# A change to a kernel

A Trainium2 kernel in raw Bass. Each change is traced through the code before it is run; then its result is given, and at the end why.

## The inputs

From the reference program:

~~~python
D_MODEL = 1024
BATCH = 1
SEQ = 512
DEPTH = 1
DEC_BATCH = 8
DEC_SEQ = 1
PAST_LEN = 2048
PAGE_SIZE = 128
M_HEADS = 4
M_HEAD_DIM = 128
M_WIDTH = M_HEADS * M_HEAD_DIM
M_CONV = 4
M_CHUNK = 64
A_HEADS = 8
A_KV_HEADS = 2
A_HEAD_DIM = 64
A_WIDTH = A_HEADS * A_HEAD_DIM
A_GROUP = A_HEADS // A_KV_HEADS
A_SCALE = A_HEAD_DIM ** -0.5
CMP_STRIDE = 16
CMP_BLOCK = 2 * CMP_STRIDE
CMP_HIDDEN = A_HEAD_DIM
SEL_BLOCK = 64
N_SEL = 16
WINDOW = 512
Q_BLOCK = 128
R_HEADS = 8
R_HEAD_DIM = 64
R_WIDTH = R_HEADS * R_HEAD_DIM
R_DECAY_RANK = 64
R_A_RANK = 64
R_GATE_RANK = 128
R_COLS = 3 * R_WIDTH + R_DECAY_RANK + R_A_RANK + R_GATE_RANK
LN_X_EPS = 64e-5
D_FF = ((-(-8 * D_MODEL // 3)) + 255) // 256 * 256
IN_SPLITS = (2 * M_WIDTH, M_WIDTH, M_WIDTH, 2 * M_HEADS,
             A_WIDTH, 6 * A_KV_HEADS * A_HEAD_DIM, 3 * A_HEADS,
             R_COLS, 3 * D_MODEL)
IN_COLS = sum(IN_SPLITS)
RMS_EPS = 1e-6
NEG = -1e30
FORCE = 1e9
~~~

The reference program's inputs, by name, type and shape:

~~~text
x_prompt: float32 [1, 512, 1024]
x_sample: float32 [8, 1, 1024]
cache_cmp_k: float32 [1, 160, 128, 2, 64]
cache_cmp_v: float32 [1, 160, 128, 2, 64]
cache_slc_k: float32 [1, 160, 128, 2, 64]
cache_slc_v: float32 [1, 160, 128, 2, 64]
cache_win_k: float32 [1, 8, 512, 2, 64]
cache_win_v: float32 [1, 8, 512, 2, 64]
state_mlstm_conv: float32 [1, 8, 3, 1024]
state_mlstm_C: float32 [1, 8, 4, 128, 128]
state_mlstm_n: float32 [1, 8, 4, 128]
state_mlstm_m: float32 [1, 8, 4]
state_rwkv_shift: float32 [1, 8, 1, 1792]
state_rwkv: float32 [1, 8, 8, 64, 64]
page_table: int32 [8, 16]
norm1_g: float32 [1, 1024]
w_in: float32 [1, 1024, 8224]
mlstm_if_bias: float32 [1, 2, 4]
mlstm_conv_w: float32 [1, 4, 1024]
mlstm_conv_b: float32 [1, 1024]
nsa_cmp_pe: float32 [1, 2, 32, 64]
nsa_cmp_w1: float32 [1, 2, 2048, 64]
nsa_cmp_w2: float32 [1, 2, 64, 64]
rwkv_mu: float32 [1, 1792]
rwkv_w0: float32 [1, 512]
rwkv_w2: float32 [1, 64, 512]
rwkv_a0: float32 [1, 512]
rwkv_a2: float32 [1, 64, 512]
rwkv_g2: float32 [1, 128, 512]
rwkv_k_k: float32 [1, 512]
rwkv_k_a: float32 [1, 512]
rwkv_r_k: float32 [1, 8, 64]
rwkv_ln_g: float32 [1, 512]
rwkv_ln_b: float32 [1, 512]
w_branch_m: float32 [1, 512, 1024]
w_branch_a: float32 [1, 512, 1024]
w_branch_r: float32 [1, 512, 1024]
w_out: float32 [1, 1024, 1024]
norm2_g: float32 [1, 1024]
w_gate_up: float32 [1, 1024, 5632]
w_down: float32 [1, 2816, 1024]
final_norm_g: float32 [1024]
~~~

## The kernel

This version passes the check below. Parts that the changes do not touch are left out, as marked.

~~~python
from contextlib import ExitStack
import concourse.bass as bass
from concourse import mybir
import numpy as np
F32 = mybir.dt.float32
I32 = mybir.dt.int32
ALU = mybir.AluOpType
ACT = mybir.ActivationFunctionType
AX = mybir.AxisListType
D, T, NS = 1024, 512, 8
TOK = T + NS
HALF = TOK // 2
# ... lines 13 to 56 left out
    at, cols, out = 0, {}, []
# ... lines 58 to 86 left out
    def step(self, engine, *name):
        return self._add(engine + "_steps", name, 1)
# ... lines 89 to 92 left out
    def so_far(self, engine):
        return self.sem(engine + "_steps"), self.count[engine + "_steps"]
# ... lines 95 to 97 left out
    def at(self, *name):
        key, value = self.known[name] if self.known else ("pe_steps", 1)
        return self.sem(key), value
def v3(ap, a):
    return ap.rearrange("p (a n) -> p a n", a=a)
def build(nc, io, known, phases):
    ctx = ExitStack()
    with ctx:
        counts = Counts(nc, ctx, known)
        sem, step, tile_done, moved, so_far, at = (counts.sem, counts.step, counts.tile_done, counts.moved,
                                                   counts.so_far, counts.at)
# ... lines 109 to 112 left out
        PS = ctx.enter_context(nc.psum_tensor("PS", [128, 8, 512], F32))
# ... lines 114 to 119 left out
        arena = sb("arena", 37900)
# ... lines 121 to 136 left out
        id128 = C("ident")
# ... lines 138 to 177 left out
        def bones(pe, src, names, which="bones"):
# ... lines 179 to 239 left out
                norm_dve(v, "norm1", X0, XN, "g1")
            def pool(p):
                p.dma_start(region(0, KT * TOK), io["x"]).then_inc(*moved("x"))
                p.dma_start(cn[:, :], io["cn"]).then_inc(*moved("cn"))
                p.dma_start(prm[:, :], io["prm"]).then_inc(*moved("prm"))
        a = 0
        def take(n):
            nonlocal a
            a += n
            return region(a - n, n)
        mixed = take(14 * TOK)
        raw = take(14 * (TOK + 1))
        LWr, AAr, KKr, TMPr = take(4 * TOK), take(4 * TOK), take(4 * TOK), take(4 * TOK)
        Gr, BNr = take(4 * TOK), take(4 * TOK)
        AT_KH = a
        KHr, CUMr = take(4 * T), take(4 * T)
        rows = take(3 * 4 * T)
        small_r = take(600)
        MX = tiles(mixed, 14)
        RC = tiles(raw, 14)
        shift = small_r[:, 0:112].rearrange("p (t b) -> p t b", t=14)
        WS = small_r[:, 112:144].rearrange("p (t b) -> p t b", t=4)
        GL = small_r[:, 144:176].rearrange("p (t c) -> p t c", t=4)
        R_, K_, V_ = MX[:, 0:4, :], MX[:, 4:8, :], MX[:, 8:12, :]
        LW, AA, KK, TMP, G, BN = (tiles(r, 4) for r in (LWr, AAr, KKr, TMPr, Gr, BNr))
        lora = region(0, 1536)
        w2a2 = rows[:, 0:512]
        g2w = rows[:, 512:1024]
        AR = raw[:, 0:4096].rearrange("p (t c k n) -> p t c k n", t=4, c=NC_, k=2)
        BH = tiles(raw[:, 4096:6144], 4)
        KH, CUM = tiles(KHr, 4), tiles(CUMr, 4)
        CUMc = CUMr.rearrange("p (t c n) -> p t c n", t=4, c=NC_)
        ROW = {n: rows[:, i * 2048:(i + 1) * 2048].rearrange("p (c t n) -> p c t n", c=NC_, t=4) for i, n in enumerate("vbk")}
        big = region(14 * TOK + 14 * (TOK + 1), 8192)
        MB = big[:, 0:4096].rearrange("p (c t k n) -> p c t k n", c=NC_, t=4, k=2)
        MK = big[:, 4096:8192].rearrange("p (c t k n) -> p c t k n", c=NC_, t=4, k=2)
        MTt, TTt, Tt = (mixed[:, i * 2048:(i + 1) * 2048].rearrange("p (g n) -> p g n", g=32) for i in range(3))
        Wt = CUMr.rearrange("p (g n) -> p g n", g=32)
        OFF = MB[:, :, :, 0, :].rearrange("p c t n -> p (c t) n")
        Ssr, SAr, SBr = rows[:, 0:2048], rows[:, 2048:4096], rows[:, 4096:6144]
        XU = small_r
        def sview(ap):
            return ap.rearrange("p (b t n) -> p b t n", b=NS, t=4)
        def per_bt(ap):
            return ap.rearrange("p t b -> p b t").unsqueeze(3).broadcast_to([128, NS, 4, 64])
        ST = [sb(f"rwkv_state{i}", 256) for i in range(2)]
        XS, US = sb("rwkv_x", 256), sb("rwkv_u", 256)
        def q4(ap):
            return v3(ap, 4)
        BANKS4 = [PS[:, 0:4, :], PS[:, 4:8, :]]
        def b4(ap):
            return v3(ap, 4)
        def sc(x, t):
            return x[:, :, T:TOK]
        MOr = raw[:, 4096:4096 + 4 * TOK]
        MO = tiles(MOr, 4)
        QKR = tiles(region(0, 8 * (T + 3)), 8)
        SFULL = region(6144, 8 * NS * 4).rearrange("p (t b j) -> p t b j", t=8, b=NS)
        EARLY_QK = 7
        def qk_evac(t, bank):
            nc.scalar.copy(QKR[:, t, 3:3 + HALF], PS[:, 2 * bank, 0:HALF]).then_inc(*step("act"))
            nc.scalar.copy(QKR[:, t, 3 + HALF:3 + T], PS[:, 2 * bank + 1, 0:T - HALF]).then_inc(*step("act"))
            nc.scalar.copy(SFULL[:, t, :, 3], PS[:, 2 * bank + 1, T - HALF:HALF]).then_inc(*step("act", "qk_evac", t))
        convst = region(6144 + 8 * NS * 4, 192).rearrange("p (t b j) -> p t b j", t=8, b=NS)
        qkr = region(AT_KH, 8 * TOK)
        QK = tiles(qkr, 8)
        def convolve(v, t):
            v.wait_ge(*at("qk_evac", t))
            cw = [col("cw", t * 4 + j) for j in range(4)]
            nc.vector.tensor_scalar(QK[:, t, 0:T], QKR[:, t, 0:T], cw[0], col("cb", t), ALU.mult, ALU.add).then_inc(*step("dve"))
            nc.vector.tensor_scalar(QK[:, t, T:TOK], SFULL[:, t, :, 0], cw[0], col("cb", t), ALU.mult, ALU.add).then_inc(*step("dve"))
            v.wait_ge(*so_far("dve"))
            for j in range(1, 4):
# ... lines 313 to 318 stand in the diff
        class Rwkv:
            def pe(pe):
                for t in range(1, 14):
                    if t >= 3:
                        pe.wait_ge(*at("raw", t - 3))
                    product(pe, start["rwkv"] + t, t % 3, XN)
                for t in (11, 12, 13):
                    pe.wait_ge(*at("raw", t))
                pe.wait_ge(*at("kk_squares"))
                bones(pe, TMP, ("kk_sums",))
                pe.wait_ge(*at("lora"))
                pe.wait_ge(*at("tanh"))
                pe.wait_ge(*at("siggd"))
                for j in range(12):
                    kind, t = j // 4, j % 4
                    if j == 0:
                        pe.wait_ge(*at("kk_max"))
                    if j >= 4:
                        pe.wait_ge(*at("lora_out", j - 4))
                    rows_ = (slice(0, 64), slice(64, 128), slice(0, 128))[kind]
                    w = (w2a2, w2a2, g2w)[kind]
                    src = MX[:, 12 + kind // 2, :]
                    for half in range(2):
                        ins = nc.tensor.matmul(PS[:, 2 * t + half, 0:HALF], w[rows_, t * 128:(t + 1) * 128],
                                               src[rows_, half * HALF:(half + 1) * HALF], start=True, stop=True)
                    ins.then_inc(*step("pe", "lora_ps", j))
                pe.wait_ge(*at("lora_out", 11))
                pe.wait_ge(*at("bonus_terms"))
                bones(pe, TMP, ("bonus_sums",))
                pe.wait_ge(*at("s_sa_terms"))
                for i in range(4):
                    ins = nc.tensor.matmul(PS[:, i, :], C("bones"), SAr[:, i * 512:(i + 1) * 512], start=True, stop=True)
                ins.then_inc(*step("pe", "s_sa"))
                pe.wait_ge(*at("s_v_terms"))
                for i in range(4):
                    ins = nc.tensor.matmul(PS[:, 4 + i, :], C("bones"), SBr[:, i * 512:(i + 1) * 512], start=True, stop=True)
                ins.then_inc(*step("pe", "s_v"))
                pe.wait_ge(*at("s_state"))
                for b in range(NS):
                    for t in range(4):
                        for h in range(2):
                            q = slice(64 * h, 64 * h + 64)
                            ins = nc.tensor.matmul(PS[q, 0, t * 8 + b:t * 8 + b + 1], sview(Ssr)[q, b, t, :],
                                                   R_[q, t, T + b:T + b + 1], start=True, stop=True)
                ins.then_inc(*step("pe", "s_y"))
                for i, src in enumerate((V_, BH, KH)):
                    if i == 1:
                        pe.wait_ge(*at("bk_hat"))
                    for c in range(NC_):
                        n = i * NC_ + c
                        bank = 1 + n // 2 % 4
                        if n % 2 == 0 and n >= 8:
                            pe.wait_ge(*at("row", n // 2 - 4))
                        for t in range(4):
                            for h in range(2):
                                q = slice(64 * h, 64 * h + 64)
                                ins = nc.tensor.matmul(PS[q, bank, (n % 2) * 256 + t * 64:(n % 2) * 256 + t * 64 + 64],
                                                       src[q, t, c * CH:(c + 1) * CH], C("id2")[q, :], start=True, stop=True)
                        if n % 2:
                            ins.then_inc(*step("pe", "row_ps", n // 2))
                pe.wait_ge(*at("hats"))
                pe.wait_ge(*at("row", 10))
                pe.wait_ge(*at("row", 11))
                for c in range(NC_):
                    o = 4 * (c % 2)
                    if c >= 2:
                        pe.wait_ge(*at("chunk_m", c - 2))
                    for t in range(4):
                        for h in range(2):
                            q = slice(64 * h, 64 * h + 64)
                            ar = AR[q, t, c, :, :].rearrange("p k n -> p (k n)")
                            cc = slice(c * CH, (c + 1) * CH)
                            nc.tensor.matmul(PS[q, o, t * 128:(t + 1) * 128], BH[q, t, cc], ar, start=True, stop=True)
# ... lines 392 to 429 left out
                for c in range(NC_):
                    pe.wait_ge(*at("st", c))
# ... lines 432 to 439 left out
                    if c < EARLY_QK:
# ... lines 441 to 449 left out
                    if c < EARLY_QK:
# ... lines 451 to 471 left out
                pe.wait_ge(*at("st", NC_))
# ... lines 473 to 478 left out
                        pe.wait_ge(*at("m_evac", n - 3))
                    product(pe, g, n % 3, XN)
                pe.wait_ge(*so_far("pe"))
            def act(act):
                for t in range(14):
                    act.wait_ge(*at("tile", start["rwkv"] + t))
                    nc.scalar.copy(halves(RC[:, t, 1:TOK + 1]), pair(t % 3)).then_inc(*step("act", "raw", t))
                act.wait_ge(*at("mixed", 13))
                nc.scalar.activation(MX[0:64, 12, :], MX[0:64, 12, :], ACT.Tanh).then_inc(*step("act", "tanh"))
                act.wait_ge(*so_far("act"))
                nc.scalar.activation(MX[:, 13, :], MX[:, 13, :], ACT.Sigmoid).then_inc(*step("act", "siggd"))
                act.wait_ge(*so_far("act"))
                act.wait_ge(*at("kk_max"))
                nc.scalar.activation(TMPr, TMPr, ACT.Sqrt).then_inc(*step("act", "kk_root"))
                act.wait_ge(*so_far("act"))
                for j in range(8):
                    act.wait_ge(*at("lora_ps", j))
                    kind, t = j // 4, j % 4
                    nc.scalar.activation(halves((LW, AA)[kind][:, t, :]), pair(t), ACT.Sigmoid,
                                                  bias=col(("w0", "a0")[kind], t)).then_inc(*step("act", "lora_out", j))
                for t in range(4):
                    act.wait_ge(*at("lora_ps", 8 + t))
                    nc.scalar.copy(halves(G[:, t, :]), pair(t)).then_inc(*step("act", "lora_out", 8 + t))
                nc.scalar.activation(LWr, LWr, ACT.Copy, scale=-float(np.exp(-0.5))).then_inc(*step("act", "lw"))
                act.wait_ge(*so_far("act"))
                nc.scalar.activation(WS, LW[:, :, T:TOK], ACT.Exp).then_inc(*step("act", "ws"))
                act.wait_ge(*at("cum"))
                act.wait_ge(*at("shift_out"))
                nc.scalar.activation(BH, CUM, ACT.Exp, scale=-1.0).then_inc(*step("act", "e_inv"))
                act.wait_ge(*at("cum_prev"))
                nc.scalar.activation(TMP[:, :, 0:T], TMP[:, :, 0:T], ACT.Exp).then_inc(*step("act", "e_prev"))
                act.wait_ge(*so_far("act"))
                nc.scalar.activation(LW[:, :, 0:T], CUM, ACT.Exp).then_inc(*step("act", "e_cum"))
                act.wait_ge(*so_far("act"))
                act.wait_ge(*at("s_state_out"))
                for i in range(12):
                    if i % 2:
                        act.wait_ge(*at("row_ps", i))
                        r = ROW["vbk"[i // 4]][:, 2 * (i % 4):2 * (i % 4) + 2, :, :].rearrange("p c t n -> p (c t n)")
                        nc.scalar.copy(r, PS[:, 1 + i % 4, :]).then_inc(*step("act", "row", i))
                for i, bank in enumerate((0, 1, 0)):
                    o_evac(act, i, bank)
                for l in range(5):
                    for x in range(2):
                        act.wait_ge(*at("w_ps", l, x))
                        nc.scalar.copy(Wt[:, 16 * x:16 * x + 16, :].rearrange("p g n -> p (g n)").rearrange("p (a n) -> p a n", a=2),
                                       PS[:, 4 + 2 * x:6 + 2 * x, :]).then_inc(*step("act", "w", l, x))
                act.wait_ge(*so_far("act"))
                o_evac(act, 3, 2)
                for c in range(NC_):
                    act.wait_ge(*at("u_ps", c))
                    if c >= 1:
                        act.wait_ge(*at("y_ps", c - 1))
                    nc.scalar.copy(US[:, :], PS[:, 1, 0:256]).then_inc(*step("act", "u_sb", c))
                    act.wait_ge(*at("y_ps", c))
                    nc.scalar.copy(YR[:, :, c * CH:(c + 1) * CH], q4(PS[:, 2, 0:256])).then_inc(*step("act", "y_sb", c))
                    if c < EARLY_QK:
                        act.wait_ge(*at("tile", start["qk"] + c))
                        act.wait_ge(*at("t_ps", 4, 1))
                        qk_evac(c, 2 + c % 2)
                act.wait_ge(*at("y_var"))
                nc.scalar.activation(TMPr, TMPr, ACT.Sqrt).then_inc(*step("act", "y_root"))
                act.wait_ge(*so_far("act"))
                act.wait_ge(*at("ifb"))
                for n, g in enumerate(LATE):
                    act.wait_ge(*at("tile", g))
                    if n < GATES:
                        qk_evac(EARLY_QK + n, n % 3)
                    elif n == GATES:
                        b = 2 * (n % 3)
                        nc.scalar.activation(halves(g24[0:24, :]), PS[0:24, b:b + 2, 0:HALF], ACT.Sigmoid).then_inc(*step("act", "g24"))
                        nc.scalar.activation(halves(LI[0:4, :]), PS[32:36, b:b + 2, 0:HALF], ACT.Identity, bias=ifb[0:4, 0:1]).then_inc(*step("act"))
                        nc.scalar.activation(halves(LF[0:4, :]), PS[64:68, b:b + 2, 0:HALF], ACT.Identity, bias=ifb[0:4, 1:2]).then_inc(*step("act"))
# ... lines 552 to 557 stand in the diff
                for t in range(14):
                    v.wait_ge(*at("raw", t))
                    nc.vector.tensor_tensor(MX[:, t, 0:T], RC[:, t, 0:T], RC[:, t, 1:T + 1], ALU.subtract).then_inc(*step("dve"))
                    nc.vector.tensor_tensor(MX[:, t, T:TOK], shift[:, t, :], RC[:, t, T + 1:TOK + 1], ALU.subtract).then_inc(*step("dve"))
                    v.wait_ge(*so_far("dve"))
                    nc.vector.scalar_tensor_tensor(MX[:, t, :], MX[:, t, :], col("mu", t), RC[:, t, 1:TOK + 1], ALU.mult, ALU.add).then_inc(*step("dve", "mixed", t))
                v.wait_ge(*so_far("dve"))
                for t in range(4):
                    nc.vector.tensor_scalar(KK[:, t, :], K_[:, t, :], col("kk", t), None, ALU.mult).then_inc(*step("dve"))
                v.wait_ge(*so_far("dve"))
                nc.vector.tensor_tensor(TMPr, KKr, KKr, ALU.mult).then_inc(*step("dve", "kk_squares"))
                v.wait_ge(*so_far("dve"))
                v.wait_ge(*at("kk_sums"))
                nc.vector.tensor_scalar(all8(TMPr), ALL8, 1e-24, None, ALU.max).then_inc(*step("dve", "kk_max"))
                v.wait_ge(*so_far("dve"))
                v.wait_ge(*at("kk_root"))
                nc.vector.reciprocal(TMPr, TMPr).then_inc(*step("dve"))
                v.wait_ge(*so_far("dve"))
                nc.vector.tensor_tensor(KKr, KKr, TMPr, ALU.mult).then_inc(*step("dve"))
                v.wait_ge(*so_far("dve"))
                for t in range(4):
                    v.wait_ge(*at("lora_out", 4 + t))
                    nc.vector.tensor_scalar(TMP[:, t, :], AA[:, t, :], 1.0, col("ka", t), ALU.subtract, ALU.mult).then_inc(*step("dve"))
                v.wait_ge(*so_far("dve"))
                nc.vector.scalar_tensor_tensor(K_, TMP, 1.0, K_, ALU.add, ALU.mult).then_inc(*step("dve"))
                v.wait_ge(*so_far("dve"))
                for t in range(4):
                    nc.vector.scalar_tensor_tensor(TMP[:, t, :], R_[:, t, :], col("rk", t), K_[:, t, :], ALU.mult, ALU.mult).then_inc(*step("dve", "bonus_terms"))
                v.wait_ge(*at("bonus_sums"))
                nc.vector.tensor_tensor(all8(BNr), ALL8, all8(mixed[:, 8 * TOK:12 * TOK]), ALU.mult).then_inc(*step("dve", "bonus"))
                v.wait_ge(*so_far("dve"))
                nc.vector.tensor_tensor(AAr, AAr, KKr, ALU.mult).then_inc(*step("dve"))
                v.wait_ge(*so_far("dve"))
                v.wait_ge(*at("s_rwkv"))
                nc.vector.tensor_tensor(sview(SAr), sview(Ssr), per_bt(KK[:, :, T:TOK]), ALU.mult).then_inc(*step("dve", "s_sa_terms"))
                v.wait_ge(*so_far("dve"))
                nc.vector.tensor_tensor(sview(SBr), C("id2").unsqueeze(1).unsqueeze(1).broadcast_to([128, NS, 4, 64]),
                                               per_bt(V_[:, :, T:TOK]), ALU.mult).then_inc(*step("dve", "s_v_terms"))
                v.wait_ge(*so_far("dve"))
                v.wait_ge(*at("ws"))
                nc.vector.tensor_tensor(sview(Ssr), sview(Ssr), per_bt(WS), ALU.mult).then_inc(*step("dve"))
                v.wait_ge(*so_far("dve"))
                v.wait_ge(*at("s_sa"))
                nc.vector.tensor_tensor(sview(SAr), BANKS4[0].rearrange("p a n -> p (a n)").rearrange("p (b t n) -> p b t n", b=NS, t=4),
                                               per_bt(AA[:, :, T:TOK]), ALU.mult).then_inc(*step("dve"))
                v.wait_ge(*so_far("dve"))
                nc.vector.tensor_tensor(Ssr, Ssr, SAr, ALU.subtract).then_inc(*step("dve"))
                v.wait_ge(*so_far("dve"))
                v.wait_ge(*at("s_v"))
                nc.vector.tensor_tensor(sview(SBr), BANKS4[1].rearrange("p a n -> p (a n)").rearrange("p (b t n) -> p b t n", b=NS, t=4),
                                               per_bt(K_[:, :, T:TOK]), ALU.mult).then_inc(*step("dve"))
                v.wait_ge(*so_far("dve"))
                nc.vector.tensor_tensor(Ssr, Ssr, SBr, ALU.add).then_inc(*step("dve", "s_state"))
                v.wait_ge(*so_far("dve"))
                v.wait_ge(*at("lw"))
                for t in range(4):
                    nc.vector.tensor_tensor_scan(CUM[:, t, :], C("reset"), LW[:, t, 0:T], 0.0, ALU.mult, ALU.add).then_inc(*step("dve", "cum"))
                v.wait_ge(*so_far("dve"))
                nc.vector.tensor_tensor(TMP[:, :, 0:T], CUM, LW[:, :, 0:T], ALU.subtract).then_inc(*step("dve", "cum_prev"))
                v.wait_ge(*so_far("dve"))
                v.wait_ge(*at("e_inv"))
                nc.vector.tensor_tensor(KH, K_[:, :, 0:T], BH, ALU.mult).then_inc(*step("dve"))
                v.wait_ge(*so_far("dve"))
                nc.vector.tensor_tensor(BH, AA[:, :, 0:T], BH, ALU.mult).then_inc(*step("dve", "bk_hat"))
                v.wait_ge(*at("e_prev"))
                v.wait_ge(*at("shift_out"))
                for t in range(4):
                    nc.vector.scalar_tensor_tensor(AR[:, t, :, 0, :], KK[:, t, 0:T].rearrange("p (c n) -> p c n", c=NC_), -1.0,
                                                          TMP[:, t, 0:T].rearrange("p (c n) -> p c n", c=NC_), ALU.mult, ALU.mult).then_inc(*step("dve"))
                v.wait_ge(*at("e_cum"))
                for t in range(4):
                    nc.vector.tensor_tensor(AR[:, t, :, 1, :], R_[:, t, 0:T].rearrange("p (c n) -> p c n", c=NC_),
                                                   LW[:, t, 0:T].rearrange("p (c n) -> p c n", c=NC_), ALU.mult).then_inc(*step("dve"))
# ... lines 631 to 672 left out
                nc.vector.memset(ST[0][:, :], 0.0).then_inc(*step("dve", "st", 0))
                v.wait_ge(*so_far("dve"))
                for c in range(NC_):
                    v.wait_ge(*at("x_ps", c))
                    nc.vector.tensor_copy(XS[:, :], PS[:, 0, 0:256]).then_inc(*step("dve", "x_sb", c))
                    if 1 <= c <= EARLY_QK:
# ... lines 679 to 688 left out
                    nc.vector.tensor_tensor(q4(nxt[:, :]), q4(nxt[:, :]), GL[:, :, c:c + 1].broadcast_to([128, 4, 64]), ALU.mult).then_inc(*step("dve", "st", c + 1))
# ... lines 690 to 700 left out
                v.wait_ge(*so_far("dve"))
                nc.vector.tensor_tensor(yr[:, :], yr[:, :], TMPr, ALU.mult).then_inc(*step("dve"))
                v.wait_ge(*so_far("dve"))
                for t in range(4):
                    nc.vector.tensor_scalar(YR[:, t, :], YR[:, t, :], col("lng", t), col("lnb", t), ALU.mult, ALU.add).then_inc(*step("dve"))
                v.wait_ge(*so_far("dve"))
                nc.vector.tensor_tensor(yr[:, :], yr[:, :], BNr, ALU.add).then_inc(*step("dve"))
                v.wait_ge(*so_far("dve"))
                nc.vector.tensor_tensor(yr[:, :], yr[:, :], Gr, ALU.mult).then_inc(*step("dve", "yr"))
                v.wait_ge(*so_far("dve"))
            def pool(p):
                nc.gpsimd.memset(RC[:, :, 0:1], 0.0).then_inc(*step("pool", "zero_col"))
                p.dma_start(small_r[:, 0:112], io["rwkv_shift"]).then_inc(*moved("shift"))
                p.dma_start(rows[:, 0:1024], io["lora"]).then_inc(*moved("lora"))
                p.wait_ge(*at("raw", 13))
                p.dma_start(io["o_shift"].rearrange("p (t b) -> p t b", t=14), RC[:, :, T:TOK + 1]).then_inc(*moved("shift_out"))
                p.wait_ge(*at("lora_ps", 11))
                p.dma_start(Ssr, io["rwkv_state"]).then_inc(*moved("s_rwkv"))
                p.wait_ge(*at("s_state"))
                p.dma_start(io["o_sS"], Ssr).then_inc(*moved("s_state_out"))
                p.wait_ge(*at("t", 4, 1))
                p.wait_ge(*at("t_ps", 4, 1))
                nc.gpsimd.memset(QKR[:, 0:EARLY_QK, 0:3], 0.0).then_inc(*step("pool", "zero_cols"))
                p.dma_start(ifb[0:4, :], io["ifb"]).then_inc(*moved("ifb"))
                p.dma_start(convst.rearrange("p t b j -> p (t b j)")[:, 0:192], io["conv"]).then_inc(*moved("conv_in"))
                p.wait_ge(*at("conv_in"))
                nc.gpsimd.tensor_copy(SFULL[:, :, :, 0:3], convst).then_inc(*step("pool", "m_conv_in"))
                p.wait_ge(*at("st", NC_))
                p.wait_ge(*at("y_ps", NC_ - 1))
                nc.gpsimd.memset(QKR[:, EARLY_QK:8, 0:3], 0.0).then_inc(*step("pool", "zero_last_cols"))
                p.dma_start(io["o_pS"], ST[NC_ % 2][:, :]).then_inc(*moved("p_state_out"))
                for n in ("shift_out", "s_state_out", "p_state_out"):
                    p.wait_ge(*at(n))
        TOP = 37900
        ym, Qr, g24 = region(TOP - 2080, 2080), region(TOP - 4160, 2080), region(TOP - 4680, TOK)
        ya = region(0, 2080)
        Q = tiles(Qr, 4)
        YM, YA = tiles(ym, 4), tiles(ya, 4)
        a = 0
        qkraw = take(8 * (T + 3))
        LI, LF, GA = take(TOK), take(TOK), take(TOK)
        assert a <= 6144
        a = 6144 + 8 * NS * 4
        a += 192
        convout = take(8 * 3 * (1 + NS)).rearrange("p (t b j) -> p t b j", t=8, b=1 + NS)
        ifb = region(7200, 2)
        qkt = take(8 * TOK)
        QKT = tiles(qkt, 8)
        assert a <= 14 * TOK + 4096
        a = 14 * TOK + 4096 + 4 * TOK
        MVr = take(4 * TOK)
        MV = tiles(MVr, 4)
        VROW = take(2048).rearrange("p (s h v) -> p s h v", s=4, h=MH)
        KROW = take(2048).rearrange("p (s h v) -> p s h v", s=4, h=MH)
        ATT = take(2 * 512)
        NMB, EMB = take(512), take(512)
        GB = take(TOK)
        CUMF, UU, MM, MS = take(T), take(T), take(T), take(T)
        UT = take(16).rearrange("p (s h) -> p s h", s=4)
        WEND = take(16).rearrange("p (s h) -> p s h", s=4)
        pC, pn = take(512), take(4)
        m0, mp, cs, wi = take(NS), take(NS), take(NS), take(NS)
        DGs = take(96)
        BC = take(96)
        SN, KW, QN = take(32), take(32), take(64)
        rD = take(512)
        HS = take(32)
        assert a <= AT_KH and AT_KH + 8 * TOK <= TOP - 4680
        SC = qkraw[:, 0:4096]
        VD = qkt[:, 0:4096]
        SC4 = v3(SC, 32)
        VD4 = v3(VD, 32)
        LATE = range(start["qk"] + EARLY_QK, start["v"] + 4)
# ... lines 774 to 783 stand in the diff
                    if i >= 4:
                        pe.wait_ge(*at("qk", 7))
                        pe.wait_ge(*at("m_row", i - 4))
# ... lines 787 to 792 stand in the diff
                        pe.wait_ge(*at("att_done", n - 2))
                    ins = nc.tensor.matmul(PS[:, n % 2, 0:T - st * 128], QK[:, 4 + h, st * 128:(st + 1) * 128], QK[:, h, st * 128:T],
                                           start=True, stop=True)
                    ins.then_inc(*step("pe", "att_ps", n))
                n = 0
                for h in range(MH):
                    if h == 0:
                        pe.wait_ge(*at("m_row", 6))
                        pe.wait_ge(*at("m_row", 7))
                        pe.wait_ge(*at("ut"))
                    else:
                        pe.wait_ge(*at("m_bc", h - 1))
                        pe.wait_ge(*at("q_evac", h - 1))
                    nc.tensor.matmul(PS[:, 6, :], C("headsel")[0:4, h * 128:(h + 1) * 128], MM[0:4, :], start=True, stop=True)
                    ins = nc.tensor.matmul(PS[:, 7, :], C("headsel")[0:4, h * 128:(h + 1) * 128], MS[0:4, :], start=True, stop=True)
                    ins.then_inc(*step("pe", "m_bc_ps", h))
                    q_k(h, 0)
                    for st in range(4):
                        w = T - st * 128
                        if st < 3:
                            q_k(h, st + 1)
                        if st == 0:
                            pe.wait_ge(*at("m_bc", h))
                            if h >= 1:
                                pe.wait_ge(*at("h_out", h - 1))
                        part(pe, start["attn"] + h, 3, range(2 * st, 2 * st + 2))
                        pe.wait_ge(*at("att_done", n))
                        nc.tensor.matmul(PS[:, 2, st * 128:T], VROW[:, st, h, :], ATT[:, n % 2 * 512:n % 2 * 512 + w], start=st == 0, stop=st == 3)
                        ins = nc.tensor.matmul(PS[:, 3, st * 128:T], C("ones"), ATT[:, n % 2 * 512:n % 2 * 512 + w], start=st == 0, stop=st == 3)
                        ins.then_inc(*step("pe", "num_ps", n))
                        n += 1
                    pe.wait_ge(*at("krow_w", h))
                    for st in range(4):
                        ins = nc.tensor.matmul(PS[:, 4, h * 128:(h + 1) * 128], KROW[:, st, h, :], VROW[:, st, h, :], start=st == 0, stop=st == 3)
                    for st in range(4):
                        ins = nc.tensor.matmul(PS[:, 5, h:h + 1], KROW[:, st, h, :], C("ones")[:, 0:1], start=st == 0, stop=st == 3)
                ins.then_inc(*step("pe", "pC_ps"))
                pe.wait_ge(*at("q_evac", MH - 1))
                pe.wait_ge(*at("dg"))
                ins = nc.tensor.matmul(PS[:, 6, 0:96], C("ones")[0:4, :], DGs[0:4, :], start=True, stop=True)
                ins.then_inc(*step("pe", "bc_ps"))
                pe.wait_ge(*at("vd"))
                for i in range(8):
                    if i >= 4:
                        pe.wait_ge(*at("vb", i - 4))
                    ins = nc.tensor.matmul(PS[:, i % 4, :], C("ones"), VD[:, i * 512:(i + 1) * 512], start=True, stop=True)
                    ins.then_inc(*step("pe", "vb_ps", i))
                pe.wait_ge(*at("sC"))
                ins = nc.tensor.matmul(PS[:, 7, 0:32], C("ones"), QN[:, 0:32], start=True, stop=True)
                for h in range(MH):
                    for b in range(NS):
                        i = h * 8 + b
                        ins = nc.tensor.matmul(PS[:, 6, 128 + i:129 + i], SC4[:, i, :], QK[:, h, T + b:T + b + 1], start=True, stop=True)
# ... lines 846 to 854 stand in the diff
                nc.scalar.activation(GB[0:4, :], GB[0:4, :], ACT.Ln, bias=1.0).then_inc(*step("act", "softplus"))
                act.wait_ge(*so_far("act"))
                for i in range(8):
                    act.wait_ge(*at("m_row_ps", i))
                    dst = (VROW, KROW)[i // 4][:, i % 4, :, :].rearrange("p h v -> p (h v)")
                    nc.scalar.copy(dst, PS[:, i % 4, :]).then_inc(*step("act", "m_row", i))
                n = 0
                for h in range(MH):
                    act.wait_ge(*at("m_bc_ps", h))
                    if h:
                        act.wait_ge(*at("h_out", h - 1))
                    nc.scalar.copy(NMB, PS[:, 6, :]).then_inc(*step("act"))
                    nc.scalar.activation(EMB, PS[:, 7, :], ACT.Exp, scale=-1.0).then_inc(*step("act", "m_bc", h))
                    act.wait_ge(*so_far("act"))
                    act.wait_ge(*at("ut"))
                    nc.scalar.activation(WEND[:, :, h], UT[:, :, h], ACT.Exp, bias=NMB[:, T - 1:T]).then_inc(*step("act", "wend", h))
                    for st in range(4):
                        act.wait_ge(*at("att_arg", n))
                        o = n % 2 * 512
                        nc.scalar.activation(ATT[:, o:o + T - st * 128], ATT[:, o:o + T - st * 128], ACT.Exp).then_inc(*step("act", "att_exp", n))
                        n += 1
                    act.wait_ge(*at("tile", start["attn"] + h))
                    nc.scalar.copy(halves(Q[:, h, :]), pair(3)).then_inc(*step("act", "q_evac", h))
                act.wait_ge(*at("s_args"))
                nc.scalar.activation(cs[0:4, :], cs[0:4, :], ACT.Exp).then_inc(*step("act"))
                nc.scalar.activation(wi[0:4, :], wi[0:4, :], ACT.Exp).then_inc(*step("act", "s_exps"))
                act.wait_ge(*at("bc"))
                nc.scalar.activation(BC[:, 64:96], BC[:, 64:96], ACT.Exp, scale=-1.0).then_inc(*step("act", "s_em"))
                act.wait_ge(*so_far("act"))
            def dve(v):
                v.wait_ge(*at("m_evac", GATES))
                nc.vector.scalar_tensor_tensor(GA[0:4, :], LF[0:4, :], -1.0, LF[0:4, :], ALU.mult, ALU.max).then_inc(*step("dve", "gabs"))
                v.wait_ge(*so_far("dve"))
                v.wait_ge(*at("zero_last_cols"))
                for t in range(EARLY_QK, 8):
                    convolve(v, t)
                for t in range(1, 8):
                    v.wait_ge(*at("qk_sig", t - 1))
                    nc.vector.scalar_tensor_tensor(QK[:, t - 1, :], QK[:, t - 1, :], 1.0 if t - 1 < 4 else KSCALE,
                                                   QKT[:, t - 1, :], ALU.mult, ALU.mult).then_inc(*step("dve", "qk", t - 1))
                v.wait_ge(*at("qk_sig", 7))
                nc.vector.scalar_tensor_tensor(QK[:, 7, :], QK[:, 7, :], KSCALE, QKT[:, 7, :], ALU.mult, ALU.mult).then_inc(*step("dve", "qk", 7))
                nc.vector.tensor_copy(convout[:, :, 0, :], QKR[:, :, T:T + 3]).then_inc(*step("dve"))
                nc.vector.tensor_copy(convout[:, :, 1:, :], SFULL[:, :, :, 1:4]).then_inc(*step("dve", "convout"))
                r = slice(0, 4)
                v.wait_ge(*at("softplus"))
                v.wait_ge(*so_far("dve"))
                nc.vector.scalar_tensor_tensor(LF[r, :], LF[r, :], 0.0, GB[r, :], ALU.min, ALU.subtract).then_inc(*step("dve"))
                v.wait_ge(*so_far("dve"))
                nc.vector.tensor_tensor_scan(CUMF[r, :], C("ones")[r, 0:1].broadcast_to([4, T]), LF[r, 0:T], 0.0, ALU.mult, ALU.add).then_inc(*step("dve"))
                v.wait_ge(*so_far("dve"))
                nc.vector.tensor_tensor(UU[r, :], LI[r, 0:T], CUMF[r, :], ALU.subtract).then_inc(*step("dve"))
                v.wait_ge(*so_far("dve"))
                nc.vector.tensor_tensor_scan(MM[r, :], UU[r, :], UU[r, :], 0.0, ALU.max, ALU.max).then_inc(*step("dve"))
                v.wait_ge(*so_far("dve"))
                nc.vector.tensor_tensor(MS[r, :], MM[r, :], CUMF[r, :], ALU.add).then_inc(*step("dve", "m_stab"))
                v.wait_ge(*so_far("dve"))
                nc.vector.tensor_scalar(MM[r, :], MM[r, :], -1.0, None, ALU.mult).then_inc(*step("dve", "m_rows"))
                v.wait_ge(*so_far("dve"))
                v.wait_ge(*at("ut_ps"))
                nc.vector.tensor_copy(UT, PS[:, 6, 0:16].rearrange("p (s h) -> p s h", s=4)).then_inc(*step("dve", "ut"))
                v.wait_ge(*so_far("dve"))
                def weight_args(h, st):
                    n = h * 4 + st
                    o, w = n % 2 * 512, T - st * 128
                    if n >= 2:
                        v.wait_ge(*at("num_ps", n - 2))
                    nc.vector.tensor_scalar(ATT[:, o:o + w], NMB[:, st * 128:T], UT[:, st, h:h + 1], 0.0, ALU.add, ALU.min).then_inc(*step("dve", "att_arg", n))
                n = 0
                for h in range(MH):
                    v.wait_ge(*at("m_bc", h))
                    weight_args(h, 0)
                    for st in range(4):
                        o, w = n % 2 * 512, T - st * 128
                        if st < 3:
                            weight_args(h, st + 1)
# ... lines 931 to 939 left out
                    for st in range(4):
                        nc.vector.tensor_scalar(KROW[:, st, h, :], KROW[:, st, h, :], WEND[:, st, h:h + 1], None, ALU.mult).then_inc(*step("dve", "krow_w", h))
# ... lines 942 to 963 left out
                for i, x in enumerate((cs, wi, mp)):
                    nc.vector.tensor_tensor(DGs[r, i * 32:(i + 1) * 32].rearrange("p (h b) -> p h b", h=4),
                                                   x[r, :].unsqueeze(1).broadcast_to([4, 4, NS]),
                                                   id128[r, 0:4].unsqueeze(2).broadcast_to([4, 4, NS]), ALU.mult).then_inc(*step("dve", "dg"))
                nc.vector.tensor_tensor(VD.rearrange("p (h b v) -> p h b v", h=4, b=NS),
                                               id128.unsqueeze(1).unsqueeze(1).broadcast_to([128, 4, NS, 128]),
# ... lines 970 to 975 left out
                nc.vector.tensor_tensor(v3(KW, 4), v3(BC[:, 32:64], 4), QK[:, 4:8, T:TOK], ALU.mult).then_inc(*step("dve"))
# ... lines 977 to 979 left out
                nc.vector.tensor_tensor(v3(QN[:, 0:32], 4), v3(SN, 4), QK[:, 0:4, T:TOK], ALU.mult).then_inc(*step("dve"))
# ... lines 981 to 1049 left out
        def hid_evac(eng_act, tag, src, kv, n, X, S):
            nc.scalar.activation(X, src, ACT.Identity, bias=PEB[:, kv:kv + 1]).then_inc(*step("act"))
            nc.scalar.activation(S, src, ACT.Sigmoid, bias=PEB[:, kv:kv + 1]).then_inc(*step("act", tag, "hid_parts", n))
# ... lines 1053 to 1067 left out
        def stall_act(act, s):
            u, third = s // 3, s % 3
            if third == 1:
# ... lines 1071 to 1073 left out
                nc.scalar.activation(halves(SGe), pair(FILL), ACT.Sigmoid).then_inc(*step("act", "e_sig", u))
# ... lines 1075 to 1091 left out
        class Attn:
            def pe(pe):
# ... lines 1094 to 1109 left out
                for i, br in enumerate((3, 5)):
                    for st in range(4):
                        ins = nc.tensor.transpose(PS[:, i, st * 128:(st + 1) * 128], KV[:, br, st * 128:(st + 1) * 128], id128)
                ins.then_inc(*step("pe", "vr_ps"))
                for st in range(4):
                    ins = nc.tensor.transpose(PS[:, 2, st * 24:st * 24 + 24], g24[0:24, st * 128:(st + 1) * 128], id128[0:24, 0:24])
# ... lines 1116 to 1136 left out
                def cmp_scores(qt):
# ... lines 1138 to 1145 left out
                    for h in range(8):
                        ins = nc.tensor.transpose(PS[0:32, 4 + h // 4, h % 4 * 128:h % 4 * 128 + 128], SCm[:, h * 32:h * 32 + 32], id128)
# ... lines 1148 to 1160 left out
                for i, (qt, g, br) in enumerate(UNITS):
# ... lines 1162 to 1174 left out
                    for kb in range(qt + 1):
                        n = KB_AT[(i, kb)]
                        for j in range(4):
                            ins = nc.tensor.transpose(PS[:, 4, j * 128:(j + 1) * 128], Pb[i % 2][:, j, kb * 128:(kb + 1) * 128], id128)
# ... lines 1179 to 1374 left out
        class Sample:
            def pe(pe):
# ... lines 1377 to 1379 left out
                for i, kv in enumerate((3, 5)):
                    for b in range(NS):
                        ins = nc.tensor.transpose(PS[0:1, 3 + 2 * i + b // 4, b % 4 * 128:b % 4 * 128 + 128], KV[:, kv, T + b:T + b + 1], id128)
# ... lines 1383 to 1386 left out
                for b in range(NS + 2):
# ... lines 1388 to 1405 left out
                    if 1 <= b <= NS:
# ... lines 1407 to 1410 left out
                        for kv in range(2):
                            for g in range(2):
                                for j in range(2):
                                    n = g * 128 + j
                                    ins = nc.tensor.matmul(PS[64 * g:64 * g + 64, 7, kv * 128:kv * 128 + 127], id128[:, 64 * j:64 * j + 64],
# ... lines 1416 to 1440 left out
                def softmax(br):
                    pe.wait_ge(*at("s_max", br))
                    ins = nc.tensor.transpose(PS[0:64, 0, 0:128], MXs[:, 0:64], id128)
# ... lines 1444 to 1456 left out
                ins = nc.tensor.transpose(PS[0:32, 4, 0:16], RSEL[0:16, 0:32], id128[0:16, 0:16])
# ... lines 1458 to 1483 left out
                for b in range(NS):
                    ins = nc.tensor.transpose(PS[:, 5, b * 8:b * 8 + 8], OH[0:8, b * 128:b * 128 + 128], id128[0:8, 0:8])
                ins.then_inc(*step("pe", "s_o_ps"))
                pe.wait_ge(*so_far("pe"))
            def act(act):
                for b in range(NS + 1):
# ... lines 1490 to 1496 left out
                    if b >= 1:
# ... lines 1498 to 1500 left out
                        for kv in range(2):
                            src = PS[:, 7, kv * 128:kv * 128 + 127]
                            nc.scalar.activation(HID[:, kv * 128:kv * 128 + 127], src, ACT.Identity, bias=PEB[:, kv:kv + 1]).then_inc(*step("act"))
                            nc.scalar.activation(HSGs[:, kv * 128:kv * 128 + 127], src, ACT.Sigmoid, bias=PEB[:, kv:kv + 1]).then_inc(*step("act", "s_hid_parts", b - 1))
# ... lines 1505 to 1513 left out
            def dve(v):
                nc.vector.memset(SC_, NEG).then_inc(*step("dve", "sc_zero"))
                v.wait_ge(*so_far("dve"))
                nc.vector.tensor_tensor(G24D[0:24, :].rearrange("p (r b h) -> p r b h", r=3, b=NS),
                                               g24[0:24, T:TOK].unsqueeze(1).unsqueeze(3).broadcast_to([24, 3, NS, 8]),
                                               id128[0:24, 0:24].rearrange("p (r h) -> p r h", r=3).unsqueeze(2).broadcast_to([24, 3, NS, 8]),
# ... lines 1520 to 1552 left out
                def softmax(br, gate):
# ... lines 1554 to 1561 left out
                    nc.vector.tensor_scalar(DGm[0:64, 0:64], id128[0:64, 0:64], MXT[0:64, :], None, ALU.mult).then_inc(*step("dve", "s_maxd", br))
# ... lines 1563 to 1637 left out
        class Merge:
# ... lines 1639 to 1655 left out
            def act(act):
                for m in range(8):
# ... lines 1658 to 1660 left out
                    nc.scalar.activation(halves(SG[m % 2]), pair(m % 2), ACT.Sigmoid).then_inc(*step("act", "gate_sig", m))
# ... lines 1662 to 1685 left out
        class Ffn:
# ... lines 1687 to 1707 left out
            def act(act):
                root_act(act, "norm2")
                for i in range(FT):
# ... lines 1711 to 1713 left out
                    nc.scalar.activation(halves(SGF[i % 2]), pair(i % 2), ACT.Sigmoid).then_inc(*step("act", "up_sig", i))
# ... lines 1715 to 1804 left out
    at = np.concatenate([[0], np.cumsum(sizes)])
# ... lines 1806 to 1908 left out
~~~

## The check

Each version is built for the chip and then run in the instruction-level simulator with its race detector on. The run must end, and the outputs must be finite and agree with the reference within bounds. A version can fail by a data race, a semaphore race, a deadlock, NaN or inf, wrong values, a read of memory that it has not written, or a refusal by the build. The simulator fills memory that was never written with NaN and refuses most reads of bytes that still belong to an earlier tile.

## Change 1, to the kernel above

~~~diff
--- before.py
+++ after.py
@@ -313,6 +313,9 @@
                 nc.vector.scalar_tensor_tensor(QK[:, t, 0:T], QKR[:, t, j:j + T], cw[j], QK[:, t, 0:T], ALU.mult, ALU.add).then_inc(*step("dve"))
                 nc.vector.scalar_tensor_tensor(QK[:, t, T:TOK], SFULL[:, t, :, j], cw[j], QK[:, t, T:TOK], ALU.mult, ALU.add).then_inc(*step("dve", "convolved", t))
                 v.wait_ge(*so_far("dve"))
+        def qk_sigmoid(act, t):
+            act.wait_ge(*at("convolved", t))
+            nc.scalar.activation(QKT[:, t, :], QK[:, t, :], ACT.Sigmoid).then_inc(*step("act", "qk_sig", t))
         def o_evac(act, i, bank):
             act.wait_ge(*at("tile", start["o"] + i))
             nc.scalar.activation(halves(MO[:, i, :]), pair(bank), ACT.Sigmoid).then_inc(*step("act", "o_evac", i))
@@ -552,6 +555,9 @@
                     else:
                         nc.scalar.copy(halves(MV[:, n - GATES - 1, :]), pair(n % 3)).then_inc(*step("act"))
                     counts.name_last("act", "m_evac", n)
+                    if n > GATES:
+                        for t in range(2 * (n - GATES - 1), min(2 * (n - GATES), EARLY_QK)):
+                            qk_sigmoid(act, t)
             def dve(v):
                 v.wait_ge(*at("shift"))
                 v.wait_ge(*at("zero_col"))
@@ -774,10 +780,6 @@
         GATES = 8 - EARLY_QK
         class Mlstm:
             def pe(pe):
-                pe.wait_ge(*at("m_rows"))
-                for st in range(4):
-                    ins = nc.tensor.transpose(PS[:, 6, st * 4:st * 4 + 4], UU[0:4, st * 128:(st + 1) * 128], id128[0:4, 0:4])
-                ins.then_inc(*step("pe", "ut_ps"))
                 for i in range(8):
                     src, h0 = (MV, 0) if i < 4 else (QK, 4)
                     st = i % 4
@@ -787,6 +789,10 @@
                     for h in range(MH):
                         ins = nc.tensor.transpose(PS[:, i % 4, h * 128:(h + 1) * 128], src[:, h0 + h, st * 128:(st + 1) * 128], id128)
                     ins.then_inc(*step("pe", "m_row_ps", i))
+                pe.wait_ge(*at("m_rows"))
+                for st in range(4):
+                    ins = nc.tensor.transpose(PS[:, 6, st * 4:st * 4 + 4], UU[0:4, st * 128:(st + 1) * 128], id128[0:4, 0:4])
+                ins.then_inc(*step("pe", "ut_ps"))
                 def q_k(h, st):
                     n = h * 4 + st
                     if n >= 2:
@@ -846,9 +852,7 @@
                 ins.then_inc(*step("pe", "s_num_ps"))
                 pe.wait_ge(*so_far("pe"))
             def act(act):
-                for t in range(8):
-                    act.wait_ge(*at("convolved", t))
-                    nc.scalar.activation(QKT[:, t, :], QK[:, t, :], ACT.Sigmoid).then_inc(*step("act", "qk_sig", t))
+                qk_sigmoid(act, 7)
                 act.wait_ge(*at("gabs"))
                 nc.scalar.activation(GB[0:4, :], GA[0:4, :], ACT.Exp, scale=-1.0).then_inc(*step("act"))
                 act.wait_ge(*so_far("act"))
~~~

### Trace

1. Hunks in order.
 - Hunk 1 adds `qk_sigmoid(act, t)`. It waits `convolved` t, reads `QK[:, t, :]`, writes `QKT[:, t, :]` and increments act_steps as `qk_sig`.
 - Hunk 2 calls it in Rwkv.act's LATE loop for n > GATES.
 - Hunk 3 removes the `m_rows` wait and the four UU transposes (bank 6, `ut_ps`) from the head of Mlstm.pe.
 - Hunk 4 puts them after the eight `m_row_ps` groups (banks 0-3, sources MV and QK).
 - Hunk 5 leaves only `qk_sigmoid(act, 7)` in Mlstm.act.

2. Does hunk 2 cover every tile? GATES = 8 - 7 = 1. n=2 gives t=0,1, n=3 gives 2,3, n=4 gives 4,5, and n=5 gives range(6, min(8, 7)), so 6. Hunk 5 adds 7, so all eight names exist once. LATE reaches n=5 if qk, gates and v tiles are contiguous (8+1+4). `name_last("act", "m_evac", n)` precedes the sigmoids, so m_evac still names the evacuation.

3. Can an early sigmoid wait for ever? Tiles 0 to 6 are convolved in DVE's chunk loop under `if 1 <= c <= EARLY_QK`, whose body is partly left out. Tile 7 is convolved in Mlstm.dve after `m_evac` GATES and `zero_last_cols`, neither needing a sigmoid. No cycle shows.

4. Which bytes does QKT cover? The start is 6144+256+192+216 = 6808 and the end 6808+4160 = 10968. AR is raw[0:4096], words 7280 to 11376, so they overlap. AR's scan readers are on PE, and ACT has passed `at("y_ps", 7)` before LATE. RC's shift columns left through `shift_out`, awaited before `e_inv`. MO starts at 11376 and MV at 13456, so both are clear.

5. `ifb` = region(7200, 2) lies inside QKT tile 0 (6808 to 7328). Its readers are the LI and LF activations at n=1, and the new writer is the sigmoid at n=2, also on ACT with the MV copy between. ScalarE is a strict FIFO queue per the Trainium skill's TensorE page, and this is a write after a read. The skill's measured hazard is read after write; it does not say that this order is unsafe. It stays a small doubt.

6. Now the PE block. After the change Mlstm.pe begins at i=0 with src = MV: `transpose(PS[:, 0, h * 128:...], src[:, h0 + h, 0:128], id128)` for h=0..3. The only waits in this loop sit under `if i >= 4:`, namely `qk` 7 and `m_row` i-4. So i=0..3 have no wait at all. Who wrote MV? ACT, by `nc.scalar.copy(halves(MV[:, n - GATES - 1, :]), pair(n % 3))` at n=2..5, named m_evac 2..5.

7. What has PE already waited for? In the LATE loop the last trip, n=5, waits `m_evac` 2 and then issues `product(pe, g, 2, XN)`. In Rwkv.pe after it comes only `pe.wait_ge(*so_far("pe"))`, a wait on PE's own steps. So by the printed lines m_evac 3, 4 and 5 (MV tiles 1, 2, 3) are not covered. m_evac 5 cannot even begin until PE's last tile is complete.

8. What covered them before? `m_rows` comes from DVE after `v.wait_ge(*at("softplus"))`. ACT issues softplus after m_evac 5, with an act_steps value above it. Thus by the printed lines the removed first wait carried MV's order; it now stands after i=7, too late for i=0..3.

9. PSUM shows the same gap. n=3 evacuates pair 0 (banks 0,1), n=4 pair 1 (banks 2,3), n=5 pair 2 (banks 4,5). The transposes at i=0,1 write banks 0,1 and i=2,3 write banks 2,3, with m_evac 3 and 4 unawaited in the printed lines. The Trainium skill's PSUM page makes a TensorE write against a ScalarE read of one bank and quadrant a collision.

10. Could a barrier between phases close it? The phase driver is left out. The printed code argues otherwise: Mlstm.dve opens with `v.wait_ge(*at("m_evac", GATES))`, a wait on the previous phase, and Rwkv.act ends with no completion wait. The new sigmoids make ACT later still: at n=4 and n=5 they stand between PE's products and the MV copies.

11. Remaining: for i>=4, `qk` 7 needs DVE past `qk_sig` 7, issued by ACT after all evacuations, so KROW's half is ordered. The moved `ut_ps` in bank 6 precedes h=0's `at("ut")` wait, and bank 6 is not in pairs 0 to 2. m_rows does not depend on m_row_ps, though ACT's m_row copies follow softplus, so there is no cycle.

12. Weighing: the ifb overwrite is a possible but weak doubt. The unguarded MV transposes race, by the printed lines, with ACT's last copies in SBUF and, through banks 0-3, in PSUM. The forecast is that the race detector stops on this before any value comparison; stale MV would come second.

Verdict before the run: it fails with a data race (chance of passing: 6 in 100).

### Result

The version failed with a data race.

~~~text
RaceCondition: Single-core race (core 0)
WRITE(arena) without proper synchronization with prior op READ(arena) which is Activation instruction #102, but this WRITE is only synchronized with Activation instructions through #97.
Prior Instruction I-8750 : ACT Activation out=[dt.float32@arena_set+4120:[[37900, 4], [1, 520]]] in=[dt.float32@PS_set+132096:[[4096, 4], [512, 2], [1, 260]], dt.float32@arena_set+7200:[[37900, 4], [1, 1]], 1, 0] func=ActivationFunctionType.Identity  update:S[act_steps]++1
Current Instruction I-8755 : ACT Activation wait:S[dve_steps]>=187 out=[dt.float32@arena_set+6808:[[37900, 128], [1, 520]]] in=[dt.float32@arena_set+27054:[[37900, 128], [1, 520]], 0, 1, 0] func=ActivationFunctionType.Sigmoid  update:S[act_steps]++1
~~~

## Trying a fix

Step 5 found it: I-8750, the LI activation, reads `ifb` at 7200; I-8755 writes QKT from 6808, synchronized only through #97, so queue order does not suffice. ACT needs `m_evac` GATES, which also covers LF. Steps 7 and 9 show PE's matching slip, if nothing in the left-out lines orders the pair; for it the wait tried is `m_evac` GATES + 4.

~~~diff
--- before.py
+++ after.py
@@ -557,4 +557,5 @@
                     counts.name_last("act", "m_evac", n)
                     if n > GATES:
+                        act.wait_ge(*at("m_evac", GATES))
                         for t in range(2 * (n - GATES - 1), min(2 * (n - GATES), EARLY_QK)):
                             qk_sigmoid(act, t)
@@ -781,4 +782,5 @@
         class Mlstm:
             def pe(pe):
+                pe.wait_ge(*at("m_evac", GATES + 4))
                 for i in range(8):
                     src, h0 = (MV, 0) if i < 4 else (QK, 4)
~~~

`m_evac` GATES names the LF activation, so the LI and LF reads of `ifb` end before QKT is written. `m_evac` GATES + 4 is the last MV copy, which orders all four MV tiles and banks 0 to 3 before the transposes. Neither wait depends on later work of its waiter, so no cycle shows. The remaining risk is an access in left-out lines that overlaps the earlier QKT writes; it looks small. Chance of passing: 88 in 100.

The patched version passed the check.

The run confirms that the patched version passes the check; it was not run on a chip. The `m_evac` GATES wait cures the `ifb` overlap and keeps the early sigmoids. The wait on `m_evac` GATES + 4 was not tested alone, and the reported race does not involve it. "show PE's matching slip" rests on left-out lines: nothing printed orders the transposes at i=0 to 3 after `m_evac` 3 to 5, but the left-out phase driver may. If it does not, the wait has the count that i=0 needs, since i=0 reads all four MV tiles.

## Why change 1 failed

By the message, ACT's issue order alone does not order two ACT instructions. Before the change, `qk_sig` 0 followed all of LATE: PE's wait on `m_evac` n - 3, then ACT's wait on that trip's `tile`, likely gave the order.

By the `ifb` overlap a chip would likely not be harmed (not run). The Trainium skill calls ScalarE's queue strict FIFO, with about 93 ns of overlap; a 520-column MV copy at 0.833 ns per element separates the `LF` read from the write.

The trace in hindsight. The trace forecast a data race, but its verdict rested on MV and banks 0-3. Step 5 found the real pair, with correct addresses, then left it at "It stays a small doubt"; the checker requires a completion wait there. Step 7, "are not covered", step 9, "PSUM shows the same gap", and step 12, "The unguarded MV transposes race", are borne out by no run: the message names none of those accesses. Step 10, "The printed code argues otherwise", was a guess about the left-out driver; by the printed lines step 8's `m_rows` chain did order MV before the change. The numbers in steps 2, 4 and 9 recount correctly.

To carry over. When ACT work moves earlier, compare its output words with what the ACT instructions before it read, small bias operands included, and look for a wait, direct or through another engine, that covers their completion. Between two ACT instructions on the same words, one of them a write, queue order alone does not satisfy this checker.
